# A change to a kernel

A Trainium2 kernel in Tile. Each change is traced through the code before it is run; then its result is given, and at the end why.

## The inputs

From the reference program:

~~~python
D_MODEL = 1024
BATCH = 1
SEQ = 128
DEPTH = 2
DEC_BATCH = 1
DEC_SEQ = 512
PAST_LEN = 128
GRID_W = 64
EPS = 1e-6
GATE_FLOOR = 1e-30
GDN_HEADS = 4
GDN_DK = 64
GDN_DV = 64
GDN_CONV = 5
GDN_CHUNK = 64
GDN_QK = GDN_HEADS * GDN_DK
GDN_W = GDN_HEADS * GDN_DV
GDN_CONV_CH = 2 * GDN_QK + GDN_W
HG_HEADS = 4
HG_DK = 64
HG_DV = 64
HG_CHUNK = 64
HG_QK = HG_HEADS * HG_DK
HG_W = HG_HEADS * HG_DV
MLA_HEADS = 4
MLA_Q_RANK = 384
MLA_KV_RANK = 256
MLA_NOPE = 128
MLA_ROPE = 64
MLA_DV = 128
MLA_QK = MLA_NOPE + MLA_ROPE
MLA_W = MLA_HEADS * MLA_DV
ROPE_BASE = 10000.0
Q_BLOCK = 128
MIX_W = GDN_W + HG_W + MLA_W
IN_SIZES = (GDN_QK, GDN_QK, GDN_W, GDN_W, 2 * GDN_HEADS, 2 * GDN_HEADS,
            HG_QK, HG_W, 2 * HG_QK, HG_W,
            MLA_Q_RANK, MLA_KV_RANK, MLA_ROPE)
IN_DIM = sum(IN_SIZES)
D_FF = -(-8 * D_MODEL // (3 * 256)) * 256
kernel_name = 'hybrid_gdn_hgrn2_mla_diffusion_step'
F32 = jnp.float32
~~~

The reference program's inputs, by name, type and shape:

~~~text
x_prompt: float32 [1, 128, 1024]
x_sample: float32 [1, 512, 1024]
cache_mla_ckv: float32 [1, 2, 128, 256]
cache_mla_krope: float32 [1, 2, 128, 64]
state_gdn: float32 [1, 2, 2, 4, 64, 64]
state_hgrn: float32 [1, 2, 2, 4, 64, 64]
c: float32 [1, 1024]
c_ctx: float32 [1024]
w_ada: float32 [2, 1024, 6144]
b_ada: float32 [2, 6144]
g_pre_mix: float32 [2, 1024]
g_post_mix: float32 [2, 1024]
g_pre_ffn: float32 [2, 1024]
g_post_ffn: float32 [2, 1024]
w_in: float32 [2, 1024, 3024]
w_out: float32 [2, 1024, 1024]
gdn_conv_w: float32 [2, 768, 5]
gdn_a_log: float32 [2, 2, 4]
gdn_dt_bias: float32 [2, 2, 4]
gdn_norm_w: float32 [2, 64]
hgrn_lb: float32 [2, 256]
hgrn_norm_w: float32 [2, 64]
mla_q_norm_w: float32 [2, 384]
mla_w_uq: float32 [2, 384, 768]
mla_kv_norm_w: float32 [2, 256]
mla_w_ukv: float32 [2, 256, 1024]
w_ffn_in: float32 [2, 1024, 5632]
w_ffn_out: float32 [2, 2816, 1024]
~~~

## The kernel

This version passes the check below. Parts that the changes do not touch are left out, as marked.

~~~python
import math
from contextlib import ExitStack
import numpy as np
import concourse.bass as bass
import concourse.tile as tile
from concourse import mybir
F32 = mybir.dt.float32
F32R = mybir.dt.float32r
U32 = mybir.dt.uint32
AF = mybir.ActivationFunctionType
ALU = mybir.AluOpType
AX = mybir.AxisListType
L = 2
D = 1024
KD = 8
TS, TP, TC = 512, 128, 128
NT = TS + TP
HALF = NT // 2
NC = NT // 64
NCS = TS // 64
NFF = 22
EPS = 1e-6
FLOOR = 1e-30
HALVES = ((0, HALF), (HALF, NT), (HALF, TS), (TS, NT))
SEGS = (((0, HALF, 0),), ((HALF, TS, 0), (TS, NT, 1)), ((HALF, TS, 0),), ((TS, NT, 1),))
BASE = (0, HALF, HALF, HALF)
WHOLE = tuple(enumerate(HALVES[:2]))
def local(piece):
    a, b = HALVES[piece]
    return slice(a - BASE[piece], b - BASE[piece])
QSCALE = 192 ** -0.5
HP = (slice(0, 64), slice(64, 128))
BUFS = {"h": 8, "r": 12, "w0": 7, "w1": 7}
NRAW = 3
WK = 4
WPRI = 20000
GPRI = 8000
ORDER = "g0 g1 i0|2*e0 i1+L0|2*m0+e1 P0|f0 a0|m1+f1"
ALAG, BLAG = 3, 1
NSP, NFILL, NPACE = 6, 8, 8
AD0, AD1 = 7, 7
SPRI = 5000
NKEEP = 6
GR = (1, 2), (1, 2)
MPRI = 8000
HPRI = 0
KPRI = 0
CPRI = 8000
T_Q, T_K, T_V, T_Z = 0, 1, 2, 3
W_AB = 8
FIRST = ((W_AB, ("g0", "g1")), (T_Z, ("g0", "g1")))
W_HG = 9
W_CQ = 19
W_CKV = 22
N_WIN = 24
V_GPM, V_GOM, V_GPF, V_GOF, V_BADA = 0, 8, 16, 24, 32
V_CONV, V_GNW, V_HNW, V_QNW, V_KNW = 80, 110, 111, 112, 115
V_ALOG, V_DT = 117, 121
NVEC = 125
C_ID, C_OBD, C_L, C_U, C_GM, C_LU = 0, 128, 256, 512, 640, 1024
C_SEL, C_PERM, C_DUP = 1152, 1168, 1296
NCST = 1552
def shape_constants():
# ... lines 64 to 67 left out
    c[:, C_ID:C_ID + 128] = np.eye(128)
    c[:, C_OBD:C_OBD + 128] = same
    c[:, C_L:C_L + 128] = same & (t[:, None] > t[None, :])
    c[:, C_L + 128:C_L + 256] = same & (t[:, None] < t[None, :])
    i = np.arange(64)
    c[:, C_U:C_U + 64] = t[:, None] <= i[None, :]
    c[:, C_U + 64:C_U + 128] = t[:, None] >= i[None, :]
    r, q = t[:, None], i[None, :]
    c[:, C_GM:C_GM + 64] = r == q
    for n, b in enumerate((2, 4, 8, 16, 32)):
        blk = (r // (2 * b)) == (q // (2 * b))
        lo = blk & ((r // b) % 2 == 1) & ((q // b) % 2 == 0)
# ... lines 80 to 96 left out
def rope_tables():
    rows = TS // 64
    row = np.repeat(np.arange(rows, dtype=np.float32), 64)
    col = np.tile(np.arange(64, dtype=np.float32), rows)
# ... lines 101 to 106 left out
    st = sn[:, f // 32, f % 16].T * np.where((f // 16) % 2 == 0, -1.0, 1.0)[:, None]
# ... lines 108 to 111 left out
def gview(arr, g):
    return arr[:, g, 0:NCS] if g < 2 else arr[:, :, NCS:NC]
def pview(t, g):
    if g < 2:
        return t.rearrange("p (c t) -> p c t", t=64)
    return t[:, 0:256].rearrange("p (d c t) -> p d c t", d=2, t=64)
def flat3(ap):
    return ap.rearrange("p c t -> p (c t)")
def all_mask(m):
    return m.unsqueeze(2).to_broadcast([128, 2, NC, 64])
def all_scal(s):
    return s.unsqueeze(3).to_broadcast([128, 2, NC, 64])
def units(g):
    if g < 2:
        return [(g, c, c * 64) for c in range(NCS)]
    return [(d, NCS + c, (d * 2 + c) * 64) for d in range(2) for c in range(NC - NCS)]
def two(ap, i0, i1):
    st = i1 - i0
    if st > 0:
        return ap[:, i0:i1 + 1:st]
    return ap[:, i0:(i1 - 1 if i1 > 0 else None):st]
class Builder:
    def __init__(self, ctx, tc, I, O, dbg=None):
        self.tc, self.nc, self.I, self.O = tc, tc.nc, I, O
        self.dbg = dbg
        mk = lambda n, **k: ctx.enter_context(tc.tile_pool(name=n, bufs=1, **k))
        self.cp = mk("const")
        self.rp = mk("region")
        self.wp = mk("weights")
        self.sp = mk("small")
        self.pp = mk("psum", space=bass.MemoryType.PSUM)
        self.dp = mk("dram", space=bass.MemoryType.DRAM)
# ... lines 144 to 146 left out
    def nm(self, s):
        self.uid += 1
        return f"{s}_{self.uid}"
    def blk(self, shape, dt=F32, tag=None):
        tag = tag or self.btag
        return self.rp.tile(list(shape), dt, tag=tag, name=self.nm(tag), bufs=BUFS[tag])
    def use(self, ptag, btag):
        self.ptag, self.btag = ptag, btag
    def small(self, tag, shape, bufs=1, dt=F32):
        return self.sp.tile(shape, dt, tag=tag, name=self.nm(tag), bufs=bufs)
    def ps(self, shape=(128, 512), tag=None):
        tag = tag or self.ptag
        if tag == "g":
            self.alt = 1 - getattr(self, "alt", 0)
            tag = f"g{self.alt}"
        return self.pp.tile(list(shape), F32, tag=tag, name=self.nm("m"), bufs=2)
    def tap(self, name, ap):
        if self.dbg is not None:
            self.dbg(self.nc, name, ap)
    def setup(self):
        nc, I = self.nc, self.I
        nc.scalar.preload_act_table_set("natural_log_exp_and_others")
        ct = self.small("ct", [128, KD, 2])
        nc.sync.dma_start(out=ct, in_=I["cT"])
        self.cst = self.cp.tile([128, NCST], F32, name="cst")
        nc.sync.dma_start(out=self.cst[:, 0:C_OBD], in_=I["cst"][:, 0:C_OBD])
        self.vec = self.cp.tile([128, L, NVEC], F32, name="vec")
        nc.sync.dma_start(out=self.vec, in_=I["vecs"])
        c = self.cst
        self.ident = c[:, C_ID:C_ID + 128]
        self.obd = c[:, C_OBD:C_OBD + 128]
        self.Lm = c[:, C_L:C_L + 256].rearrange("p (d j) -> p d j", d=2)
        self.U = c[:, C_U:C_U + 128].rearrange("p (d j) -> p d j", d=2)
        self.GM = c[:, C_GM:C_GM + 384].rearrange("p (b j) -> p b j", b=6)
        self.lo16, self.up16 = c[:, C_LU:C_LU + 64], c[:, C_LU + 64:C_LU + 128]
        self.sel = c[:, C_SEL:C_SEL + 16].rearrange("p (h j) -> p h j", h=2)
        self.perm = c[:, C_PERM:C_PERM + 128]
        self.dup = c[:, C_DUP:C_DUP + 256].rearrange("p (r j) -> p r j", r=2)
        self.onesD = self.cp.tile([128, 128], F32, name="onesD")
        nc.vector.memset(self.onesD, 1.0 / D)
        self.epst = self.cp.tile([128, 1], F32, name="epst")
        nc.vector.memset(self.epst, EPS)
        self.onet = self.cp.tile([128, 1], F32, name="onet")
        nc.vector.memset(self.onet, 1.0)
        self.drP = [self.dp.tile([8, 2 * NC, 16, 16], F32, name=f"drP{i}") for i in range(2)]
        self.drT = [self.dp.tile([8, 2 * NC, 16, 16], F32, name=f"drT{i}") for i in range(2)]
        self.xd = [self.dp.tile([128, KD, NT], F32, name=f"xd{i}") for i in range(3)]
        self.mods, self.mod = {}, {}
        e = self.small("ce", [128, KD, 2])
        nc.scalar.activation(e, ct, AF.Exp, scale=-1.0)
        nc.vector.tensor_scalar_add(e, e, 1.0)
        nc.vector.reciprocal(e, e)
        self.sc = self.cp.tile([128, KD, 32], F32, name="silu_c")
        nc.vector.memset(self.sc, 0.0)
        nc.vector.tensor_tensor(out=self.sc[:, :, 0:2], in0=ct, in1=e, op=ALU.mult)
        lb = self.small("lbe", [128, L, 2])
        nc.sync.dma_start(out=lb, in_=I["lb"])
        mxl = self.small("lbm", [128, 2])
        nc.vector.tensor_tensor(out=mxl, in0=lb[:, 0], in1=lb[:, 1], op=ALU.max)
        for l in range(L):
            nc.vector.tensor_tensor(out=lb[:, l], in0=lb[:, l], in1=mxl, op=ALU.subtract)
        nc.scalar.activation(lb, lb, AF.Exp)
        sm = self.small("lbs", [128, 2])
        nc.vector.tensor_tensor(out=sm, in0=lb[:, 0], in1=lb[:, 1], op=ALU.add)
        nc.vector.reciprocal(sm, sm)
        self.lb = self.cp.tile([128, L, 2], F32, name="lbounds")
        self.lb1 = self.cp.tile([128, L, 2], F32, name="lbounds1")
        g = self.small("lbg", [128, L, 2])
        for l in range(L):
            nc.vector.tensor_tensor(out=g[:, l], in0=lb[:, l], in1=sm, op=ALU.mult)
# ... lines 217 to 220 left out
    def ada(self, l, groups, tag, btag, depth):
# ... lines 222 to 224 left out
        if l not in self.mods:
            self.mods[l] = self.small("mods", [128, 48, 2], bufs=2)
        mods = self.mods[l]
        for ng in groups:
# ... lines 229 to 239 left out
            unit += 1
            nc.scalar.activation(row, acc, AF.Copy)
            tp = self.ps(tag=tag)
            for b in range(4):
# ... lines 244 to 249 left out
                                        in1=bv.unsqueeze(2).to_broadcast([128, 4, 2]), op=ALU.add)
            self.ada_end(l, ng)
    def start(self, xs, tag, btag, depth):
        nc, I = self.nc, self.I
        ring = [self.blk([128, 2, 512], tag=btag) for _ in range(depth)]
        unit = 0
        bada = self.vec[:, 0, V_BADA:V_BADA + 16].rearrange("p (q f b) -> p q f b", q=2, f=2)
        gpm = self.vec[:, 0, V_GPM:V_GPM + 8].rearrange("p (f b) -> p f b", f=2)
        h = [(self.wide("h", F32R), self.wide("h", F32R)) for _ in range(2)]
        for f in range(2):
            acc = self.ps((64, 512), tag)
            for k in range(KD):
                for q in range(2):
                    raw = ring[unit // 2 % depth][:, unit % 2]
                    unit += 1
                    nc.sync.dma_start(out=raw, in_=I["w_ada"][0, 0, k, f + 2 * q])
                    nc.tensor.matmul(acc[32 * q:32 * q + 32, :], lhsT=self.sc[:, k, :], rhs=raw,
                                     start=(k == 0), stop=(k == KD - 1), tile_position=(0, 32 * q))
            row = self.small("row", [64, 512], bufs=1)
            nc.scalar.activation(row, acc, AF.Copy)
            tp = self.ps((128, 4, 2, 32), tag)
            for b in range(4):
                nc.tensor.transpose(tp[:, b].rearrange("p q r -> p (q r)"), row[:, b * 128:(b + 1) * 128], self.ident[0:64, 0:64])
            md = self.small("md", [128, 2, 4, 2], bufs=2)
            for q in range(2):
                nc.vector.tensor_tensor(out=md[:, q], in0=tp[:, :, q, 0:2],
                                        in1=bada[:, q, f].unsqueeze(2).to_broadcast([128, 4, 2]), op=ALU.add)
            G = self.small("mg", [128, 4, 2], bufs=2)
            nc.vector.tensor_scalar_add(G, md[:, 1], 1.0)
            nc.vector.tensor_tensor(out=G, in0=G, in1=gpm[:, f].unsqueeze(2).to_broadcast([128, 4, 2]), op=ALU.mult)
            for s in range(2):
                self.modulate(xs[s], h[s], G, md[:, 0], s, f * 4)
        nc.sync.dma_start(out=self.cst[:, C_OBD:], in_=I["cst"][:, C_OBD:])
        return h
    def ada_end(self, l, ng):
        nc = self.nc
        mods = self.mods[l]
        def gv(off):
            return self.vec[:, l, off:off + 8].unsqueeze(2).to_broadcast([128, 8, 2])
        def gain(nme, sc, off):
            t = self.small(nme, [128, 8, 2], bufs=2)
            nc.vector.tensor_scalar_add(t, sc, 1.0)
            nc.vector.tensor_tensor(out=t, in0=t, in1=gv(off), op=ALU.mult)
            return t
        def gate(nme, gt, off):
            t = self.small(nme, [128, 8, 2], bufs=2)
            nc.vector.tensor_tensor(out=t, in0=gt, in1=gv(off), op=ALU.mult)
            return t
        m = self.mod.setdefault(l, {})
        if ng == 0:
            m["sh1"] = mods[:, 0:8]
            m["G1"] = gain("G1", mods[:, 8:16], V_GPM)
        if ng == 1:
            m["sh2"] = mods[:, 24:32]
            m["P1"] = gate("P1", mods[:, 16:24], V_GOM)
        if ng == 2:
            m["G2"] = gain("G2", mods[:, 32:40], V_GPF)
            m["P2"] = gate("P2", mods[:, 40:48], V_GOF)
    def after(self, inst, earlier):
        dep = mybir.DependencyInfo(mybir.DependencyClass.NoSync, mybir.DependencyReason.DATA)
        self.tc.add_manual_dep(inst.ins, earlier.ins.name, dep, reason="activation table order")
    def rstd_from(self, dst, src, scale=1.0):
        nc = self.nc
        ln = nc.scalar.activation(dst, src, AF.Ln, bias=self.epst, scale=scale)
        if self.table is not None:
            self.after(ln, self.table)
            self.table = None
        nc.scalar.activation(dst, dst, AF.Exp, scale=-0.5)
    def stat(self, btag):
        return self.blk([128, 4, HALF], tag=btag)
    def stat_add(self, st, src, k, sl=slice(0, HALF)):
        nc = self.nc
        t = st[:, 1 + k % 2, sl] if k else st[:, 0, sl]
        nc.scalar.activation(t, src, AF.Square)
        if k:
            nc.vector.tensor_tensor(out=st[:, 0, sl], in0=st[:, 0, sl], in1=t, op=ALU.add)
    def stat_end(self, st, tag, sl=slice(0, HALF)):
        ps = self.ps((128, sl.stop - sl.start), tag)
        self.nc.tensor.matmul(ps, lhsT=self.onesD, rhs=st[:, 0, sl], start=True, stop=True)
        rs = st[:, 3, sl]
        self.rstd_from(rs, ps)
        return rs
    def wide(self, btag, dt=F32):
        ts = [self.blk([128, 4, HALF], dt, btag) for _ in range(2)]
        return lambda k: ts[k // 4][:, k % 4]
    def x_load(self, src, half, btag):
        a, b = HALVES[half]
        ts = [self.blk([128, 4, HALF], tag=btag) for _ in range(2)]
        for g in range(2):
            self.nc.sync.dma_start(out=ts[g], in_=src[:, 4 * g:4 * g + 4, a:b])
        return ts, (lambda k: ts[k // 4][:, k % 4])
    def x_store(self, dst, half, ts):
        a, b = HALVES[half]
        for g in range(2):
            self.nc.sync.dma_start(out=dst[:, 4 * g:4 * g + 4, a:b], in_=ts[g])
    def unit(self, x, half, tag, btag):
        st = self.stat(btag)
        for k in range(KD):
            self.stat_add(st, x(k), k)
        rs = self.stat_end(st, tag)
        for k in range(KD):
            self.nc.vector.tensor_tensor(out=x(k), in0=x(k), in1=rs, op=ALU.mult)
    def modulate(self, x, h, G, sh, half, k0):
        nc = self.nc
        h0 = HALVES[half][0]
        for i in range(4):
            xk, hk, lk = x(k0 + i), h[0](k0 + i), h[1](k0 + i)
            for (a, b, s) in SEGS[half]:
                v, hi = xk[:, a - h0:b - h0], hk[:, a - h0:b - h0]
                nc.scalar.activation(hi, v, AF.Identity, bias=sh[:, i, s:s + 1], scale=G[:, i, s:s + 1])
                nc.vector.tensor_scalar(out=v, in0=v, scalar1=G[:, i, s:s + 1], scalar2=sh[:, i, s:s + 1], op0=ALU.mult, op1=ALU.add)
            nc.vector.tensor_tensor(out=lk, in0=xk, in1=hk.bitcast(F32), op=ALU.subtract)
    def norm_mod(self, x, st, G, sh, half, tag):
# ... lines 363 to 366 left out
        for k in range(KD):
            u = self.small("u", [128, HALF], bufs=2)
            for (a, b, s) in SEGS[half]:
                a, b = a - h0, b - h0
# ... lines 371 to 379 left out
    def post_norm(self, x, y, st, P, piece, tag, nxt=None):
        nc = self.nc
        sl = local(piece)
        rs = self.stat_end(st, tag, sl)
        for k in range(KD):
            for (a, b, s) in SEGS[piece]:
                v = y(k)[:, a - BASE[piece]:b - BASE[piece]]
                nc.vector.scalar_tensor_tensor(out=v, in0=v, scalar=P[:, k, s:s + 1], in1=st[:, 3, a - BASE[piece]:b - BASE[piece]],
                                               op0=ALU.mult, op1=ALU.mult)
            nc.vector.tensor_tensor(out=x(k)[:, sl], in0=x(k)[:, sl], in1=y(k)[:, sl], op=ALU.add)
            if nxt is not None:
                self.stat_add(nxt, x(k), k)
    def split(self, hi, lo, src):
        self.nc.scalar.activation(hi, src, AF.Copy)
        self.nc.vector.tensor_tensor(out=lo, in0=src, in1=hi.bitcast(F32), op=ALU.subtract)
    def weights(self, dram, nk, keep=None, again=False):
        nc = self.nc
        with self.tc.high_priority(offset=WPRI):
            raw = self.wp.tile([128, WK * 128], F32, tag="raw", name=self.nm("raw"), bufs=NRAW)
            wh = self.wp.tile([128, WK, 128], F32R, tag="wh", name=self.nm("wh"), bufs=2)
            wl = keep if keep is not None else self.wp.tile([128, WK, 128], F32R, tag="wl", name=self.nm("wl"), bufs=2)
            r3 = raw.rearrange("p (k n) -> p k n", n=128)
            nc.sync.dma_start(out=r3[:, :nk], in_=dram)
            if again:
                nc.scalar.activation(wh[:, :nk], r3[:, :nk], AF.Copy)
            else:
                self.split(wh[:, :nk], wl[:, :nk], r3[:, :nk])
        return wh, wl
    def gemm_acc(self, ps, dram, rhs, nk, k0, keep=None, again=False):
        n = min(WK, nk - k0)
        wh, wl = self.weights(dram[:, k0:k0 + n], n, None if keep is None else keep[:, k0:k0 + n], again)
        for k in range(n):
            kk = k0 + k
            for i, (w, e) in enumerate(((wh, 0), (wh, 1), (wl, 0))):
                for h in ps:
                    self.nc.tensor.matmul(ps[h], lhsT=w[:, k], rhs=rhs(e, kk, h),
                                          start=(kk == 0 and i == 0), stop=(kk == nk - 1 and i == 2))
    def gemm_ps(self, halves, tags=("g0", "g1")):
        return {h: self.pp.tile([128, HALVES[h][1] - HALVES[h][0]], F32, tag=tags[h % 2], name=self.nm("g"), bufs=2) for h in halves}
    def gemm(self, dram, rhs, nk, halves=(0, 1), keep=None, again=False):
        ps = self.gemm_ps(halves)
        for k0 in range(0, nk, WK):
            self.gemm_acc(ps, dram, rhs, nk, k0, keep, again)
        return ps
    def out(self, ps, dst):
        for h, p in ps.items():
            a, b = HALVES[h]
            self.nc.scalar.activation(dst[:, a:b], p, AF.Copy)
    def log_sigmoid(self, dst, src, t):
        nc = self.nc
        nc.scalar.activation(t, src, AF.Abs)
        nc.scalar.activation(t, t, AF.Exp, scale=-1.0)
        nc.scalar.activation(t, t, AF.Ln, bias=self.onet)
        nc.vector.scalar_tensor_tensor(out=dst, in0=src, scalar=0.0, in1=t, op0=ALU.min, op1=ALU.subtract)
    def gates(self, l, ps):
        nc = self.nc
        mkab = self.mkab
        for h, (a, b) in WHOLE:
            nc.scalar.activation(mkab[0:80, a:b], ps[h][0:80], AF.Copy)
        ab = self.ps((128, NC, 8))
        for c in range(NC):
            for hp in range(2):
                nc.tensor.matmul(ab[hp * 64:hp * 64 + 64, c], lhsT=mkab[64:80, c * 64:c * 64 + 64],
                                 rhs=self.sel[64:80, hp], start=True, stop=True)
        abv = ab.rearrange("p c (y n) -> p y n c", y=2)
        def bc(ap):
            return ap.unsqueeze(2).to_broadcast([128, 4, NC])
        xa = self.small("ga_x", [128, 2, 4, NC])
        nc.vector.tensor_tensor(out=xa[:, 0], in0=abv[:, 0], in1=bc(self.vec[:, l, V_DT:V_DT + 4]), op=ALU.add)
        nc.vector.tensor_scalar_mul(xa[:, 1], abv[:, 1], -1.0)
        t = self.small("ga_t", [128, 2, 4, NC])
        nc.scalar.activation(t, xa, AF.Abs)
        nc.scalar.activation(t, t, AF.Exp, scale=-1.0)
        nc.scalar.activation(t, t, AF.Ln, bias=self.onet)
        nc.vector.scalar_tensor_tensor(out=t, in0=xa, scalar=0.0, in1=t, op0=ALU.max, op1=ALU.add)
        beta = self.small("beta", [128, 4, NC])
        nc.scalar.activation(beta, t[:, 1], AF.Exp, scale=-1.0)
        na = self.small("ga_n", [128, 4])
        nc.scalar.activation(na, self.vec[:, l, V_ALOG:V_ALOG + 4], AF.Exp)
        nc.vector.tensor_scalar_mul(na, na, -1.0)
        g = self.small("gates", [128, 4, NC])
        nc.vector.tensor_tensor(out=g, in0=t[:, 0], in1=bc(na), op=ALU.mult)
        cg = self.ps((128, 3, 4, NC))
        for d in range(2):
            for pr in range(2):
                u = pr * 2 + d
                nc.tensor.matmul(cg[:, 0, u], lhsT=self.Lm[:, d], rhs=g[:, u], start=True, stop=True)
                nc.tensor.matmul(cg[:, 2, u], lhsT=self.Lm[:, 1 - d], rhs=g[:, u], start=True, stop=True)
        nc.tensor.matmul(cg[:, 1].rearrange("p n c -> p (n c)"), lhsT=self.obd, rhs=g.rearrange("p n c -> p (n c)"),
                         start=True, stop=True)
        eg = self.small("eg", [128, 3, 4, NC])
        nc.vector.tensor_tensor(out=eg[:, 2], in0=cg[:, 2], in1=g, op=ALU.add)
        nc.scalar.activation(eg[:, 0:2], cg[:, 0:2], AF.Exp)
        nc.scalar.activation(eg[:, 2], eg[:, 2], AF.Exp)
        nc.vector.tensor_scalar_mul(eg[:, 2], eg[:, 2], -1.0)
        nc.vector.tensor_tensor(out=eg[:, 0], in0=eg[:, 0], in1=beta, op=ALU.mult)
        self.g, self.beta, self.btail, self.egl, self.ngc = g, beta, eg[:, 0], eg[:, 1], eg[:, 2]
        self.tap(f"g{l}", g)
        self.tap(f"beta{l}", beta)
    def conv(self, l, ps, j, cb, acc):
        nc = self.nc
        for a in (0, TS + 2, NT + 4):
            nc.gpsimd.memset(cb[:, a:a + 2], 0.0)
        nc.scalar.activation(cb[:, 2:2 + HALF], ps[0], AF.Copy)
        nc.scalar.activation(cb[:, 2 + HALF:2 + TS], ps[1][:, 0:TS - HALF], AF.Copy)
        nc.scalar.activation(cb[:, 4 + TS:4 + NT], ps[1][:, TS - HALF:HALF], AF.Copy)
        w = lambda i: self.vec[:, l, V_CONV + j * 5 + i:V_CONV + j * 5 + i + 1]
        nc.vector.tensor_scalar_mul(acc, cb[:, 0:NT + 2], w(0))
        for i in range(1, 5):
            nc.vector.scalar_tensor_tensor(out=acc, in0=cb[:, i:i + NT + 2], scalar=w(i), in1=acc, op0=ALU.mult, op1=ALU.add)
    def token_major(self, srcs, dsts):
        nc = self.nc
        n = len(srcs)
        jobs = [(w, i) for w in range(n) for i in range(NCS // 2)] + [(w, NCS // 2) for w in range(n)]
        e = 0
        while jobs:
            w0, i0 = jobs[0]
            if i0 < NCS // 2:
                cur, jobs = jobs[:4], jobs[4:]
            else:
                cur, jobs = jobs, []
            t = self.ps((128, len(cur), 128))
            for k, (w, i) in enumerate(cur):
                nc.tensor.transpose(t[:, k], srcs[w](i), self.ident)
            for cp in range(2):
                for hp in range(2):
                    s = t[cp * 64:cp * 64 + 64, :, hp * 64:hp * 64 + 64]
                    if i0 < NCS // 2:
                        outs = [(dsts[w0][hp * 64:hp * 64 + 64, cp:NCS:2], s)]
                    else:
                        outs = [(dsts[w][hp * 64:hp * 64 + 64, NCS + cp], s[:, k]) for k, (w, i) in enumerate(cur)]
                    for o_, s_ in outs:
                        e += 1
                        if e % 3:
                            nc.scalar.activation(o_, s_, AF.Copy)
                        else:
                            nc.vector.tensor_copy(o_, s_)
    def gdn_raw(self, l, pr, inp, KQ, VT):
        nc = self.nc
        segs = ((0, TS, 0), (TS, NT, 2))
        for j in (T_Z, T_K, T_Q, T_V):
# ... lines 521 to 524 left out
                    self.log_sigmoid(z, ps[h], VT[:, 0, a:b])
                    nc.scalar.activation(z, z, AF.Exp)
                    nc.vector.tensor_tensor(out=z, in0=z, in1=ps[h], op=ALU.mult)
                continue
            cb = self.blk([128, NT + 6])
            acc = self.blk([128, NT + 2])
            e = cb[:, 0:NT + 2]
            self.conv(l, ps, j * 2 + pr, cb, acc)
            self.log_sigmoid(e, acc, e)
            nc.scalar.activation(e, e, AF.Exp)
            if j == T_V:
                for a, b, o in segs:
                    nc.vector.tensor_tensor(out=VT[:, 0, a:b], in0=acc[:, a + o:b + o], in1=e[:, a + o:b + o], op=ALU.mult)
                continue
            nc.vector.tensor_tensor(out=acc, in0=acc, in1=e, op=ALU.mult)
            nc.scalar.activation(e, acc, AF.Square)
            for a, b, o in segs:
                ss = self.ps((128, b - a))
                nc.tensor.matmul(ss, lhsT=self.obd, rhs=e[:, a + o:b + o], start=True, stop=True)
                self.rstd_from(e[:, a + o:b + o], ss)
                c0, c1 = a // 64, b // 64
                nc.vector.scalar_tensor_tensor(
                    out=KQ[:, 1 - j, c0:c1], in0=acc[:, a + o:b + o].rearrange("p (c t) -> p c t", t=64),
                    scalar=0.125 if j == T_Q else 1.0, in1=e[:, a + o:b + o].rearrange("p (c t) -> p c t", t=64),
                    op0=ALU.mult, op1=ALU.mult)
        self.tap(f"KQ{l}{pr}", KQ)
    def gdn_main(self, l, pr, KQ, VT):
        nc = self.nc
        u0 = pr * 2
        flat = lambda ap: ap.rearrange("p d c t -> p (d c t)")
        beta, btail, egl, ngc, g = (ap[:, u0:u0 + 2] for ap in (self.beta, self.btail, self.egl, self.ngc, self.g))
        E = self.blk([128, 2, NC, 64])
        EG = self.blk([128, 2, NC, 64])
        gU = self.blk([128, 2, NC, 64])
        nc.vector.tensor_tensor(out=gU, in0=all_mask(self.U), in1=all_scal(g), op=ALU.mult)
        for gi in range(3):
            for which, dst in ((0, E), (1, EG)):
                t = self.ps()
                if gi < 2:
                    r = gU[:, gi, 0:NCS].rearrange("p c t -> p (c t)")
                    nc.tensor.matmul(t, lhsT=self.Lm[:, gi] if which == 0 else self.obd, rhs=r, start=True, stop=True)
                elif which == 0:
                    for d in range(2):
                        nc.tensor.matmul(t[:, d * 128:d * 128 + 128], lhsT=self.Lm[:, d],
                                         rhs=gU[:, d, NCS:].rearrange("p c t -> p (c t)"), start=True, stop=True)
                else:
                    nc.tensor.matmul(pview(t, 2), lhsT=self.obd, rhs=gU[:, :, NCS:], start=True, stop=True)
                nc.scalar.activation(gview(dst, gi), pview(t, gi), AF.Exp)
        P = self.blk([128, 2, NC, 64])
        nc.vector.tensor_tensor(out=P, in0=E, in1=all_scal(beta), op=ALU.mult)
        nc.vector.tensor_tensor(out=E, in0=E, in1=all_mask(self.U), op=ALU.mult)
        for c0 in range(0, NC, 4):
            n = min(4, NC - c0)
            t = self.ps((128, n, 2, 64))
            for c in range(n):
                for h in HP:
                    nc.tensor.matmul(t[h, c], lhsT=KQ[h, 0, c0 + c], rhs=KQ[h, :, c0 + c], start=True, stop=True)
            for w, dst in ((0, P), (1, E)):
                for d in range(2):
                    o = dst[:, d, c0:c0 + n]
                    nc.vector.tensor_tensor(out=o, in0=o, in1=t[:, :, w], op=ALU.mult)
        att = E
        self.tap(f"P{l}{pr}", P)
        self.tap(f"att{l}{pr}", att)
        drP, drT = self.drP[pr], self.drT[pr]
        for gp in range(8):
            b = gp % 4
            nc.sync.dma_start(out=drP[gp].rearrange("u j i -> j u i"),
                              in_=P[gp * 16:gp * 16 + 16].rearrange("p d c t -> p (d c) t")[:, :, b * 16:b * 16 + 16])
        lanes = self.blk([128, 2, 2, 16, 16])
        LN, W = lanes[:80, 0], lanes[:80, 1]
        lanes2 = self.blk([128, 2, 2, 16, 16])
        A = lanes2[:80, 0]
        lane_io = lambda dr, d: dr[:, d * NC:d * NC + NC].rearrange("g c j i -> g c (j i)")
        for d in range(2):
            nc.sync.dma_start(out=LN[:, d].rearrange("p j i -> p (j i)"), in_=lane_io(drP, d))
        X = self.blk([128, 2, NC, 64])
        nc.gpsimd.memset(X, 0.0)
        nc.gpsimd.memset(W, 0.0)
        nc.gpsimd.memset(W.rearrange("p d r s -> p d (r s)")[:, :, ::17], 1.0)
# ... lines 605 to 619 left out
        K_, V = KQ[:, 1], VT[:, 0].rearrange("p (c t) -> p c t", t=64)
        self.token_major([lambda i: KQ[:, 0, 2 * i:2 * i + 2].rearrange("p c t -> p (c t)"), lambda i: VT[:, 0, i * 128:i * 128 + 128]], [K_, V])
        QD = EG
        PZ = self.blk([128, 2, NC, 64])
# ... lines 624 to 627 left out
        Y = self.blk([128, 2, NC, 64])
        nc.vector.transpose(flat(Y), flat(X))
        TR = self.blk([128, 2, NC, 64])
        fs_ = lambda ap, w: ap.rearrange("p c (b f i) -> p (c b) f i", b=2, f=2)[:, :, w]
        for w in range(2):
            nc.vector.tensor_copy(fs_(TR[:, 0], w), fs_((X[:, 0], Y[:, 1])[w], w))
            nc.vector.tensor_copy(fs_(TR[:, 1], w), fs_((X[:, 1], Y[:, 0])[w], w))
        grp = ((0, NCS), (NCS, NC))
        for a, b in grp:
            t = self.ps((128, b - a, 64))
            for c in range(a, b):
                for h in HP:
                    nc.tensor.matmul(t[h, c - a], lhsT=Pc[h, c], rhs=TR[h, 0, c], start=True, stop=True)
            nc.scalar.activation(Z[:, a:b], t, AF.Copy, scale=-1.0)
            t = self.ps((128, b - a, 64))
            for c in range(a, b):
                for h in HP:
                    nc.tensor.matmul(t[h, c - a], lhsT=TR[h, 1, c], rhs=Z[h, c], start=True, stop=True)
            nc.vector.copy_predicated(X[:, 0, a:b], msk(self.lo16, b - a).bitcast(U32), t)
            nc.vector.copy_predicated(Y[:, 1, a:b], msk(self.up16, b - a).bitcast(U32), t)
        T0, T1 = X[:, 0], Y[:, 1]
        R = self.blk([128, 2, NC, 64])
# ... lines 650 to 652 left out
        for c in range(NC):
            for b in (0, 64):
                lo, up = slice(b, b + 32), slice(b + 32, b + 64)
                nc.tensor.matmul(t[up, c], lhsT=P[lo, 0, c, 32:64], rhs=T0[lo, c, 0:32], start=True, stop=True)
                nc.tensor.matmul(t[lo, c], lhsT=P[up, 1, c, 0:32], rhs=T1[up, c, 32:64], start=True, stop=True)
        Ws = Z[:, :, 0:32]
        nc.scalar.activation(Ws, t, AF.Copy)
        t = self.ps((128, NC, 32))
        for c in range(NC):
            for b in (0, 64):
                lo, up = slice(b, b + 32), slice(b + 32, b + 64)
                nc.tensor.matmul(t[lo, c], lhsT=Ws[up, c], rhs=R[up, 0, c, 32:64], start=True, stop=True)
                nc.tensor.matmul(t[up, c], lhsT=Ws[lo, c], rhs=R[lo, 1, c, 0:32], start=True, stop=True)
        for b in (0, 64):
            lo, up = slice(b, b + 32), slice(b + 32, b + 64)
            nc.vector.tensor_scalar_mul(R[lo, 0, :, 32:64], t[lo], -1.0)
            nc.scalar.activation(R[up, 1, :, 0:32], t[up], AF.Copy, scale=-1.0)
        self.tap(f"R{l}{pr}", R)
        SH = self.blk([128, 2, NC, 64])
        VN = self.blk([128, 2, NC, 64])
# ... lines 673 to 676 left out
        bc2 = lambda ap: ap.unsqueeze(2).to_broadcast([128, 2, 64])
        nc.sync.dma_start(out=two(SHf, 0, NC + NCS - 1), in_=self.I["gst"][l, :, :, pr])
        nc.vector.memset(two(SHf, NCS, 2 * NC - 1), 0.0)
        for step in range(NCS):
            for c0, n in ((0, NCS), (NCS, NC - NCS)):
                if step >= n:
                    continue
# ... lines 684 to 687 left out
                for d in range(2):
                    for h in HP:
                        nc.tensor.matmul(ks[h, d], lhsT=KQ[h, 0, cs[d]], rhs=SH[h, d, cs[d]], start=True, stop=True)
                r = self.small(f"st_r{pr}", [128, 2, 64], bufs=1)
                for d in range(2):
                    nc.vector.scalar_tensor_tensor(out=r[:, d], in0=ks[:, d], scalar=ngc[:, d, cs[d]:cs[d] + 1], in1=V[:, cs[d]],
                                                   op0=ALU.mult, op1=ALU.add)
                xx = self.ps((128, 2, 64))
                for d in range(2):
                    for h in HP:
                        nc.tensor.matmul(xx[h, d], lhsT=R[h, d, cs[d]], rhs=r[h, d], start=True, stop=True)
                if not (last and c0 == 0):
                    vt = self.small(f"st_v{pr}", [128, 2, 64], bufs=1)
                    nc.vector.tensor_tensor(out=vt, in0=xx, in1=bc2(two(bt, i0, i1)), op=ALU.mult)
                nc.vector.tensor_tensor(out=two(VNf, i0, i1), in0=xx, in1=bc2(two(bf, i0, i1)), op=ALU.mult)
                if last and c0 == 0:
                    continue
                ds = self.ps((128, 2, 64))
                for d in range(2):
                    for h in HP:
                        nc.tensor.matmul(ds[h, d], lhsT=K_[h, cs[d]], rhs=vt[h, d], start=True, stop=True)
                if last:
                    sto = self.small("stout", [128, 2, 64], bufs=2)
                for d in range(2):
                    dst = sto[:, d] if last else SH[:, d, cs[d] + 1 - 2 * d]
# ... lines 713 to 717 left out
    def mix_out(self, dst, terms):
        nc = self.nc
        for c0, c1 in ((0, NCS), (NCS, NC)):
            n = c1 - c0
            ot = self.ps((128, n * 64))
            for c in range(c0, c1):
                for h in HP:
                    o = ot[h, (c - c0) * 64:(c - c0) * 64 + 64]
                    ts = terms(h, c)
                    for i, (a, b) in enumerate(ts):
                        nc.tensor.matmul(o, lhsT=a, rhs=b, start=(i == 0), stop=(i == len(ts) - 1))
                yield
            nc.scalar.activation(dst[:, c0 * 64:c1 * 64], ot, AF.Copy)
    def hgrn_raw(self, l, pr, inp, st, halves):
        nc = self.nc
# ... lines 733 to 740 left out
        for half in halves:
            a, b = HALVES[half]
            u = self.small("u", [128, HALF], bufs=2)
            self.log_sigmoid(gate[:, a:b], ps[half], u)
            nc.scalar.activation(gate[:, a:b], gate[:, a:b], AF.Exp)
    def hgrn_main(self, l, pr, qv, f):
        nc = self.nc
        Q, VT = qv[:, 0], qv[:, 1]
        lb, lb1 = self.lb[:, l, pr:pr + 1], self.lb1[:, l, pr:pr + 1]
        grp = ((0, NCS), (NCS, NC))
        QP = self.blk([128, 2, NT])
        KS = self.blk([128, 2, NT])
# ... lines 753 to 758 left out
        nc.scalar.activation(f, f, AF.Exp)
        nc.scalar.activation(KS, KS, AF.Copy, scale=lb1)
        nc.scalar.activation(f, f, AF.Identity, scale=lb1, bias=lb)
        nc.vector.tensor_scalar_max(f, f, FLOOR)
        AV = self.blk([128, 2, NC, 64])
        att, VK = AV[:, 0], AV[:, 1]
        KT = self.blk([128, 2, NC, 64])
        self.token_major([lambda i: VT[:, i * 128:i * 128 + 128]], [VK])
        def halves_of(t, c, h, b):
            v = t[h, 0, c * 64:c * 64 + 64]
            return bass.AP(v.tensor, v.offset, [[v.ap[0][0], 64], [2 * b, 32 // b], [NT + b, 2], [1, b]])
        def merge(lhs, rhs, mask):
            for a, b in grp:
                t = self.ps((128, b - a, 64))
                for c in range(a, b):
                    for h in HP:
                        o = t[h, c - a]
                        r = rhs(c, h)
                        if len(r.shape) > 2:
                            o = o.rearrange("p (n s b) -> p n s b", n=r.shape[1], s=2)
                        nc.tensor.matmul(o, lhsT=lhs(c, h), rhs=r, start=True, stop=True)
                if mask is None:
                    nc.scalar.activation(att[:, a:b], t, AF.Copy)
                else:
                    nc.vector.copy_predicated(att[:, a:b], mask.unsqueeze(1).to_broadcast([128, b - a, 64]).bitcast(U32), t)
# ... lines 784 to 798 left out
        for bi in range(6):
            b = 1 << bi
            KM = pair[:, 1 - bi % 2]
            for s in range(2):
                nc.scalar.activation(sides(KM, b)[s], sides(KS[:, s], b)[s], AF.Copy)
            merge(lambda c, h: KM[h, cc(c)], lambda c, h: halves_of(QP, c, h, b), None if bi == 0 else self.GM[:, bi])
            if bi == 0:
                merge(lambda c, h: kd[h, cc(c)], lambda c, h: Q[h, cc(c)], self.GM[:, 0])
            T = prod[b]
# ... lines 808 to 817 left out
        SH = self.blk([128, 2, NC, 64])
        SHf = SH.rearrange("p d c t -> p (d c) t")
        nc.sync.dma_start(out=two(SHf, 0, NC + NCS - 1), in_=self.I["hst"][l, :, :, pr])
        nc.vector.memset(two(SHf, NCS, 2 * NC - 1), 0.0)
        sto = self.small("stout", [128, 2, 64], bufs=2)
        for gi in range(3):
            kv = self.ps()
            for d, c, k in units(gi):
                for h in HP:
                    nc.tensor.matmul(kv[h, k:k + 64], lhsT=KT[h, d, c], rhs=VK[h, c], start=True, stop=True)
            us = units(gi)
            for d in ((gi,) if gi < 2 else (0, 1)):
                seq = [u for u in us if u[0] == d]
                if d == 1:
                    seq = seq[::-1]
                for n, (_, c, k) in enumerate(seq):
                    last = n == len(seq) - 1
                    if last and gi < 2:
                        continue
                    dst = sto[:, d] if last else SH[:, d, c + (1 if d == 0 else -1)]
# ... lines 838 to 842 left out
    def finish_mixer(self, o, g, nw, btag):
# ... lines 844 to 847 left out
        for h, (a, b) in WHOLE:
            ss = self.ps((128, HALF))
            nc.tensor.matmul(ss, lhsT=self.obd, rhs=work[:, a:b], start=True, stop=True)
            self.rstd_from(work[:, a:b], ss, scale=1.0 / 64)
        nc.vector.scalar_tensor_tensor(out=o, in0=o, scalar=nw, in1=work, op0=ALU.mult, op1=ALU.mult)
        nc.vector.tensor_tensor(out=o, in0=o, in1=g, op=ALU.mult)
        self.split(mix[:, 0], mix[:, 1], o)
        return mix
    def rms_tiles(self, l, raw, off, ss):
        nc = self.nc
        n = len(raw)
        for a, b in HALVES[:2]:
            ps = self.ps((128, HALF), "g")
            nc.tensor.matmul(ps, lhsT=self.onesD, rhs=ss[:, a:b], start=True, stop=True)
            rs = ss[:, a:b]
            self.rstd_from(rs, ps, scale=float(D) / (n * 128))
            for k in range(n):
                nc.vector.scalar_tensor_tensor(out=raw[k][:, a:b], in0=raw[k][:, a:b], scalar=self.vec[:, l, off + k:off + k + 1],
                                               in1=rs, op0=ALU.mult, op1=ALU.mult)
    def mla_raw(self, l, ml, inp, sums):
        nc = self.nc
        for raw, w0, off, ss in ((ml[0], W_CKV, V_KNW, sums[:, 0]), (ml[1], W_CQ, V_QNW, sums[:, 1])):
            for k, dst in enumerate(raw):
                ps = inp(w0 + k)
                with self.tc.high_priority(offset=MPRI):
                    self.out(ps, dst)
                    for h, (a, b) in WHOLE:
                        if k == 0:
                            nc.scalar.activation(ss[:, a:b], dst[:, a:b], AF.Square)
                            continue
                        sq = self.small("su", [128, HALF], bufs=2)
                        nc.scalar.activation(sq, dst[:, a:b], AF.Square)
                        nc.vector.tensor_tensor(out=ss[:, a:b], in0=ss[:, a:b], in1=sq, op=ALU.add)
# ... lines 881 to 883 left out
    def mla_proj(self, l, ckv, cq):
        nc = self.nc
        I = self.I
# ... lines 887 to 894 left out
        cxh = self.blk([128, 2, 2, TC + TP], F32R, "r")
        self.split(cxh[:, 0, :, 0:TC], cxh[:, 1, :, 0:TC], cx)
        for k in range(2):
            with self.tc.high_priority(offset=CPRI):
                self.split(ch[k][:, 0], ch[k][:, 1], ckv[k][:, 0:TS])
            with self.tc.high_priority(offset=CPRI):
                self.split(cxh[:, 0, k, TC:], cxh[:, 1, k, TC:], ckv[k][:, TS:NT])
        ko = TS + TC
        kraw = self.blk([128, ko + TP + TS])
        t = kraw[:, ko + TP:]
        kraw = kraw[:, 0:ko + TP]
        for w in range(2):
            for a, b in ((0, TS), (TS, NT)):
                if w == 1 and a == TS:
                    continue
                ps = self.ps((128, b - a))
                nc.tensor.matmul(ps, lhsT=self.dup[0:64, w], rhs=self.mkab[0:64, a:b], start=True, stop=True)
                if a == TS:
                    nc.scalar.activation(kraw[:, ko:], ps, AF.Copy)
                elif w == 0:
                    nc.vector.tensor_tensor(out=kraw[:, 0:TS], in0=rope[:, 0], in1=ps, op=ALU.mult)
                else:
# ... lines 917 to 920 left out
        V = [self.blk([128, 2, 512], tag="r") for j in range(3)]
# ... lines 922 to 924 left out
        with self.tc.high_priority(offset=CPRI):
            self.split(kr[0], kr[1], kraw)
        qh = [self.blk([128, 2, NT], F32R) for _ in range(3)]
        for k in range(3):
            with self.tc.high_priority(offset=CPRI):
                self.split(qh[k][:, 0], qh[k][:, 1], cq[k])
        for h in range(4):
            wh, wl = self.weights(I["w_uk"][l, h], 2)
            ps = [self.pp.tile([128, n], F32, tag=f"g{j}", name=self.nm("g"), bufs=2) for j, n in enumerate((TS, TC + TP))]
            for k in range(2):
                for i, (w, e) in enumerate(((wh, 0), (wh, 1), (wl, 0))):
                    st, sp = (k == 0 and i == 0), (k == 1 and i == 2)
                    nc.tensor.matmul(ps[0], lhsT=w[:, k], rhs=ch[k][:, e], start=st, stop=sp)
                    nc.tensor.matmul(ps[1], lhsT=w[:, k], rhs=cxh[:, e, k], start=st, stop=sp)
            with self.tc.high_priority(offset=KPRI):
                self.split(kn[h][:, 0, 0:TS], kn[h][:, 1, 0:TS], ps[0])
                self.split(kn[h][:, 0, TS:], kn[h][:, 1, TS:], ps[1][:, 0:TC])
                self.split(knp[0][:, h], knp[1][:, h], ps[1][:, TC:])
            yield
        wv = [self.weights(I["w_uv"][l, k].rearrange("p (k n) -> p k n", n=128), WK) for k in range(2)]
        wvh, wvl = ([w[e].rearrange("p k n -> p (k n)") for w in wv] for e in range(2))
        for kt in range(6):
            ps = self.pp.tile([128, 512], F32, tag=f"g{kt % 2}", name=self.nm("g"), bufs=2)
            for k in range(2):
                if kt >= 4:
                    a = [cxh[:, e, k, (kt - 4) * 128:(kt - 3) * 128] for e in range(2)]
                else:
                    a = [ch[k][:, e, kt * 128:kt * 128 + 128] for e in range(2)]
                for i, (x_, w) in enumerate(((a[0], wvh), (a[1], wvh), (a[0], wvl))):
                    nc.tensor.matmul(ps, lhsT=x_, rhs=w[k], start=(k == 0 and i == 0), stop=(k == 1 and i == 2))
            with self.tc.high_priority(offset=KPRI):
# ... lines 956 to 982 left out
    def attention(self, l, state, mix, heads):
# ... lines 984 to 987 left out
        def scores(i, h, qt):
# ... lines 989 to 991 left out
            P = ring["P"][:, i % 2]
# ... lines 993 to 1021 left out
        def spread(i, h, qt, P):
            if i % 2 == 0:
                ring["T"] = self.blk([128, 2, NT], tag="h")
            PT = ring["T"][:, i % 2]
# ... lines 1026 to 1063 left out
    def silu_mul(self, fs, pa, pb):
        nc = self.nc
        for h in pa:
            a, b = HALVES[h]
            u = self.small("su", [128, HALF], bufs=2)
            self.last_silu = nc.scalar.activation(u, pa[h], AF.Silu)
            nc.vector.tensor_tensor(out=u, in0=u, in1=pb[h], op=ALU.mult)
            self.split(fs[:, 0, a:b], fs[:, 1, a:b], u)
    def chain(self, job, steps):
        pace, names = job.split("*") if "*" in job else ("1", job)
        def run():
            for x in names.split("+"):
                g = steps[x[0]](int(x[1]))
                if g is not None:
                    yield from g
        return int(pace), run()
    def together(self, jobs):
        runs = [[n, g, (self.ptag, self.btag)] for n, g in jobs]
        while runs:
            for r in list(runs):
                self.use(*r[2])
                for _ in range(r[0]):
                    if next(r[1], runs) is runs:
                        runs.remove(r)
                        break
                r[2] = (self.ptag, self.btag)
    def layer(self, l, h):
# ... lines 1091 to 1114 left out
        terms, gd, mix, st, mb = [None] * 4, [None] * 2, [None] * 8, [None, None], []
        def gdn(pr):
            self.use(f"c{pr}", f"w{pr}")
            gd[pr] = (rb([128, 2, NC, 64]), rb([128, 2, NT]))
            self.gdn_raw(l, pr, inp, *gd[pr])
            if pr == 0:
                fill(100)
            terms[pr] = self.gdn_main(l, pr, *gd[pr])
        def gdn_end(pr):
            self.use(f"c{pr}", f"w{pr}")
            KQ, VT = gd[pr]
            yield from self.mix_out(VT[:, 0], terms[pr])
            mix[pr] = self.finish_mixer(VT[:, 0], VT[:, 1], self.vec[:, l, V_GNW:V_GNW + 1], f"w{pr}")
        def mla_in():
            r = mb or [rb([128, 2, NT]) for _ in range(2)]
            st[0] = [r[0][:, 0], r[0][:, 1]], [r[1][:, 0], r[1][:, 1], r2[:, 0]]
            yield from self.mla_raw(l, st[0], inp, rb([128, 2, NT]))
        def mla():
            self.use("g", "h")
            st[1] = yield from self.mla_proj(l, *st[0])
        def hgrn_in(pr):
            if hs[pr] is None:
                if hg[0] is None:
                    hg[0] = rb([128, 2, NT])
                hs[pr] = (rb([128, 2, NT]), rb([128, 2, NT]), hg[0][:, pr])
                if not mb:
                    mb.extend(rb([128, 2, NT]) for _ in range(2))
                yield from self.hgrn_raw(l, pr, inp, hs[pr], (0, 1))
            else:
                yield from self.hgrn_raw(l, pr, inp, hs[pr], (1,))
        def hgrn(pr):
            self.use(f"c{pr}", f"w{pr}")
            terms[2 + pr] = yield from self.hgrn_main(l, pr, hs[pr][0], hs[pr][1])
        def hgrn_end(pr):
            self.use(f"c{pr}", f"w{pr}")
            yield from self.mix_out(hs[pr][0][:, 0], terms[2 + pr])
            mix[2 + pr] = self.finish_mixer(hs[pr][0][:, 0], hs[pr][2], self.vec[:, l, V_HNW:V_HNW + 1], f"w{pr}")
# ... lines 1152 to 1217 left out
    def run(self):
        self.setup()
        xs = [self.x_load(self.I["xT"], s, "r")[1] for s in range(2)]
        for s in range(2):
            self.unit(xs[s], s, f"c{s}", "w1")
        h = self.start(xs, "c0", "w0", 7)
        for l in range(L):
            h = self.layer(l, h)
def body(tc, I, O, dbg=None):
    with ExitStack() as ctx:
        Builder(ctx, tc, I, O, dbg).run()
# ... lines 1229 to 1236 left out
    def vec(n, cols):
        return f[n].reshape(L, cols, 128).transpose(2, 0, 1)
    def dup(v):
        return np.concatenate([v, v], axis=1).T[:, :, None]
    cw = f["gdn_conv_w"].reshape(L, 6, 128, 5).transpose(2, 0, 1, 3).reshape(128, L, 30)
    def perhead(v):
        o = v.reshape(L, 2, 2, 2).transpose(3, 0, 2, 1).reshape(2, L, 4)
        return np.repeat(o, 64, axis=0)
# ... lines 1245 to 1257 left out
    def take(n, i0, n_):
        return w[:, :, off[n][0] + i0:off[n][0] + i0 + n_]
# ... lines 1260 to 1268 left out
    def tiles(m):
        l, k, n = m.shape
        return m.reshape(l, k // 128, 128, n // 128, 128).transpose(0, 3, 2, 1, 4)
# ... lines 1272 to 1284 left out
    def st(v):
        return v[0].reshape(L, 2, 2, 2, 64, 64).transpose(0, 3, 4, 1, 2, 5).reshape(L, 128, 2, 2, 64)
# ... lines 1287 to 1291 left out
_OUTS = {"yT": (128, KD, NT), "ckv": (L, 128, 2, TP), "kr": (L, 64, TP), "gst": (L, 128, 2, 2, 64), "hst": (L, 128, 2, 2, 64)}
def results(r):
    y = np.asarray(r["yT"]).transpose(2, 1, 0).reshape(NT, D)
    ckv = np.asarray(r["ckv"]).transpose(0, 3, 2, 1).reshape(1, L, TP, 256)
    kr = np.asarray(r["kr"]).transpose(0, 2, 1)[None]
    def st(v):
        return np.ascontiguousarray(np.asarray(v).reshape(L, 2, 64, 2, 2, 64).transpose(0, 3, 4, 1, 2, 5).reshape(1, L, 2, 4, 64, 64))
    return (np.ascontiguousarray(y[None, TS:]), np.ascontiguousarray(y[None, :TS]), np.ascontiguousarray(ckv),
            np.ascontiguousarray(kr), st(r["gst"]), st(r["hst"]))
def kernel(**inputs):
# ... lines 1302 to 1305 left out
    for name, a in layout(inputs).items():
        arrays[f"in_{name}_dram"] = a
        I[name] = nc.dram_tensor(f"in_{name}_dram", a.shape, mybir.dt.from_np(a.dtype), kind="ExternalInput").ap()
    for name, shape in _OUTS.items():
        O[name] = nc.dram_tensor(f"out_{name}_dram", shape, F32, kind="ExternalOutput").ap()
# ... lines 1311 to 1315 left out
~~~

## The check

Each version is built for the chip and then run in the instruction-level simulator with its race detector on. The run must end, and the outputs must be finite and agree with the reference within bounds. A version can fail by a data race, a semaphore race, a deadlock, NaN or inf, wrong values, a read of memory that it has not written, or a refusal by the build. The simulator fills memory that was never written with NaN and refuses most reads of bytes that still belong to an earlier tile. Tile gives a tile its slot at its first write; tiles of one tag take their slots in the order in which the code first writes them, while other ready work may be reordered; a deadlock over slots is found when the kernel is built.

## Change 1, to the kernel above

~~~diff
--- before.py
+++ after.py
@@ -280,6 +280,10 @@
             for s in range(2):
                 self.modulate(xs[s], h[s], G, md[:, 0], s, f * 4)
         nc.sync.dma_start(out=self.cst[:, C_OBD:], in_=I["cst"][:, C_OBD:])
+        cr = self.cp.tile([128, 384], F32R, name="cstr")
+        nc.scalar.activation(cr[:, 0:256], self.cst[:, C_L:C_L + 256], AF.Copy)
+        nc.scalar.activation(cr[:, 256:384], self.cst[:, C_OBD:C_OBD + 128], AF.Copy)
+        self.LmR, self.obdR = cr[:, 0:256].rearrange("p (d j) -> p d j", d=2), cr[:, 256:384]
         return h
     def ada_end(self, l, ng):
         nc = self.nc
@@ -473,6 +477,10 @@
         nc.scalar.activation(eg[:, 2], eg[:, 2], AF.Exp)
         nc.vector.tensor_scalar_mul(eg[:, 2], eg[:, 2], -1.0)
         nc.vector.tensor_tensor(out=eg[:, 0], in0=eg[:, 0], in1=beta, op=ALU.mult)
+        gh = self.small("gh", [128, 4, NC], dt=F32R)
+        gl = self.small("gl", [128, 4, NC], dt=F32R)
+        self.split(gh, gl, g)
+        self.g2 = gh, gl
         self.g, self.beta, self.btail, self.egl, self.ngc = g, beta, eg[:, 0], eg[:, 1], eg[:, 2]
         self.tap(f"g{l}", g)
         self.tap(f"beta{l}", beta)
@@ -555,20 +563,25 @@
         beta, btail, egl, ngc, g = (ap[:, u0:u0 + 2] for ap in (self.beta, self.btail, self.egl, self.ngc, self.g))
         E = self.blk([128, 2, NC, 64])
         EG = self.blk([128, 2, NC, 64])
-        gU = self.blk([128, 2, NC, 64])
-        nc.vector.tensor_tensor(out=gU, in0=all_mask(self.U), in1=all_scal(g), op=ALU.mult)
+        gU = []
+        for part in self.g2:
+            gU.append(self.blk([128, 2, NC, 64], F32R))
+            nc.vector.tensor_tensor(out=gU[-1], in0=all_mask(self.U), in1=all_scal(part.bitcast(F32)[:, u0:u0 + 2]), op=ALU.mult)
         for gi in range(3):
             for which, dst in ((0, E), (1, EG)):
                 t = self.ps()
-                if gi < 2:
-                    r = gU[:, gi, 0:NCS].rearrange("p c t -> p (c t)")
-                    nc.tensor.matmul(t, lhsT=self.Lm[:, gi] if which == 0 else self.obd, rhs=r, start=True, stop=True)
-                elif which == 0:
+                for i, gu in enumerate(gU):
+                    st, sp = i == 0, i == 1
+                    if gi < 2:
+                        r = gu[:, gi, 0:NCS].rearrange("p c t -> p (c t)")
+                        nc.tensor.matmul(t, lhsT=self.LmR[:, gi] if which == 0 else self.obdR, rhs=r, start=st, stop=sp)
+                    elif which == 1:
+                        nc.tensor.matmul(pview(t, 2), lhsT=self.obdR, rhs=gu[:, :, NCS:], start=st, stop=sp)
+                if gi == 2 and which == 0:
                     for d in range(2):
-                        nc.tensor.matmul(t[:, d * 128:d * 128 + 128], lhsT=self.Lm[:, d],
-                                         rhs=gU[:, d, NCS:].rearrange("p c t -> p (c t)"), start=True, stop=True)
-                else:
-                    nc.tensor.matmul(pview(t, 2), lhsT=self.obd, rhs=gU[:, :, NCS:], start=True, stop=True)
+                        for i, gu in enumerate(gU):
+                            nc.tensor.matmul(t[:, d * 128:d * 128 + 128], lhsT=self.LmR[:, d],
+                                             rhs=gu[:, d, NCS:].rearrange("p c t -> p (c t)"), start=i == 0, stop=i == 1)
                 nc.scalar.activation(gview(dst, gi), pview(t, gi), AF.Exp)
         P = self.blk([128, 2, NC, 64])
         nc.vector.tensor_tensor(out=P, in0=E, in1=all_scal(beta), op=ALU.mult)
~~~

### Trace

1. The hunks in order.
 - `start`: a const-pool tile `cr` [128, 384] F32R, two ScalarE copies out of `cst`, and the names `self.LmR` and `self.obdR`.
 - `gates`: small tiles `gh` and `gl` [128, 4, NC] F32R, a `split` of `g`, and `self.g2`.
 - `gdn_main`, masks: `gU` becomes a list of two F32R region blocks (tag w0 or w1) instead of one F32 block.
 - `gdn_main`, matmuls: each product into PSUM tile `t` becomes a two-matmul group over the hi and lo parts.

2. Constants: are the source columns loaded before the copies? `nc.sync.dma_start(out=self.cst[:, C_OBD:], in_=I["cst"][:, C_OBD:])` stands directly above them. It covers 128 to 1551. The copies read 256:512 (`C_L`) and 128:256 (`C_OBD`), both inside that range. Tile tracks the read after the write and adds the DMA wait. `cr` columns 0:256 and 256:384 fill all 384. `rearrange("p (d j) -> p d j", d=2)` gives j = 128, the same shape as `self.Lm`. The printed constants are masks of 0 and 1, so rounding to F32R leaves them exact. `run` calls `self.start` before any `layer`, so both names exist before `gdn_main` uses them.

3. Split of the gate: `gh` comes from `activation(hi, src, AF.Copy)` and `gl` from `src - hi.bitcast(F32)`. `g` was written in full by `out=g, in0=t[:, 0], in1=bc(na)`, over 128 partitions and 4 × 10 columns. `dt=F32R` is a keyword that `small` accepts. Each tile has one buffer, so could layer 1 overwrite `gh` while pair 1 of layer 0 still reads it? The layer 1 tile takes its slot only after the last reader of the old tile, the mask multiply of `gdn_main(1)`. Those readers come earlier in the program and do not depend on layer 1's gates, so there is neither a cycle nor a race.

4. Mask multiply: `part.bitcast(F32)[:, u0:u0 + 2]` is [128, 2, 10]. `all_scal` makes it [128, 2, 10, 64], as `all_mask(self.U)` is. For pair 0, u0 = 0 and units 0 and 1 are read; for pair 1, u0 = 2 and units 2 and 3. `g[:, u]` uses u = pr*2 + d, which agrees. Each value is an F32R value times 0 or 1, so the second rounding into F32R loses nothing. Both inputs are SBUF operands that start at partition 0, so the VectorE hazard of inputs in different quadrants does not arise.

5. Matmul trips.
 - gi = 0, which = 0: `r` is `gu[:, 0, 0:8]`, 512 columns, into `t` [128, 512], exactly one 2 KiB bank. i = 0 has start and no stop; i = 1 has no start and stop. The lhsT is `LmR[:, 0]`.
 - gi = 1, which = 1: lhsT is `obdR`, direction 1, same two trips.
 - gi = 2, which = 0: in the first loop neither branch fires. The block below then runs d = 0 with hi and lo into columns 0:128, followed by d = 1 into 128:256.
 - gi = 2, which = 1: `pview(t, 2)` is [128, 2, 2, 64], matched by `gu[:, :, NCS:]`.

 Every path executes, with the sum hi + lo.

6. Does the start flag of d = 1 damage d = 0 in the same bank? The Trainium skill's PSUM page says a `first_mm` matmul clears the written-bits of the whole bank in the quadrants it touches, but not the data. Group d = 0 has already received its second matmul when d = 1 begins, since the d loop is outermost and matmuls complete in program order. No later matmul accumulates on 0:128, so the cleared bits harm nothing. `pview` then reads columns 0:256, all written. The read by ScalarE follows through Tile's dependency on the bank.

7. Operand types: lhsT and rhs are both F32R in every changed matmul. Their producers are ScalarE or VectorE instructions with F32R outputs, as with the `wh`/`wl` and `mix` operands. Moving sizes are 512, 128 and 256.

8. Accuracy: hi + lo keeps `g` up to the F32R rounding of a remainder that is already small, and the mask side is exact. The sums are exponent arguments, so the change in `E` and `EG` should be tiny. `egl` and `ngc` still come from the plain fp32 product, and the mismatch is of the same small size.

9. Region slots: w0 and w1 have 7 each. Can the second `gU` block deadlock? First writes run gU[0], gU[1], E, EG, P. The live set then is 5 at most, apart from `cb` and `acc` of `gdn_raw`, whose last readers stand before `gdn_main` and need none of these slots. Once the `Exp` inputs are formed, both gU blocks are free, well before `lanes`, `lanes2` and `X`, where E, EG and P are still held. The peak is therefore not raised. Whether `ada`'s ring shares the tag at that moment is in left-out lines.

10. Space. The growth is 1536 bytes for `cr` and 320 for `gh` and `gl`, 1856 in all. Region: 34 blocks × 5120 = 174080. Weights: 7 × 2048 = 14336. Const: 6208 + 1000 + 512 + 8 + 1024 + 32, about 8784, or 8896 padded to 32 bytes. Small: setup about 256, `mods` 768, `row` 2048, `md`, `mg` and the gains 704, `u` and `su` 5120, the `gates` group about 1472, `st_r`, `st_v` and `stout` 3072, totalling 13440. The sum is 210752. Against the 208 KiB (212992 bytes) that the Trainium skill gives as approximately usable, 2240 bytes remained before and 384 remain now. Small tiles of `attention` and other left-out parts, and where `mkab` lives (possibly half of a region block), are not shown. This suspicion stays open: the true limit and the unseen tiles decide it, and nothing printed shows an overflow.

11. Neighbours: `self.table` and the `Ln`/`Exp` ordering are untouched. AF.Copy sits in every activation table set, by the skill's ScalarE page, so the added copies force no table change and cannot meet a missing entry.

12. Weighing. The data flow, accumulation flags, slots and types all close. The riskiest new access is the second start in the shared bank at gi = 2; it closes on the d-outer loop that completes each group first. The only live doubt is the 1856 bytes of SBUF against a narrow margin, which would be a build refusal. The forecast is a pass, with that refusal as the main alternative.

Verdict before the run: it passes the check (chance of passing: 77 in 100).

### Result

The version passed the check.

## Why change 1 passed

A near version read memory that it had not written, or went out of bounds:

~~~text
RuntimeError: Attempt to read data for sbuf tensor cst_75 (id: 7) accessed memory that's uninitialized
~~~

From that version to this one:

~~~diff
--- before.py
+++ after.py
@@ -181,8 +181,4 @@
         self.lo16, self.up16 = c[:, C_LU:C_LU + 64], c[:, C_LU + 64:C_LU + 128]
         self.sel = c[:, C_SEL:C_SEL + 16].rearrange("p (h j) -> p h j", h=2)
-        cr = self.cp.tile([128, 384], F32R, name="cstr")
-        nc.scalar.activation(cr[:, 0:256], c[:, C_L:C_L + 256], AF.Copy)
-        nc.scalar.activation(cr[:, 256:384], c[:, C_OBD:C_OBD + 128], AF.Copy)
-        self.LmR, self.obdR = cr[:, 0:256].rearrange("p (d j) -> p d j", d=2), cr[:, 256:384]
         self.perm = c[:, C_PERM:C_PERM + 128]
         self.dup = c[:, C_DUP:C_DUP + 256].rearrange("p (r j) -> p r j", r=2)
@@ -285,4 +281,8 @@
                 self.modulate(xs[s], h[s], G, md[:, 0], s, f * 4)
         nc.sync.dma_start(out=self.cst[:, C_OBD:], in_=I["cst"][:, C_OBD:])
+        cr = self.cp.tile([128, 384], F32R, name="cstr")
+        nc.scalar.activation(cr[:, 0:256], self.cst[:, C_L:C_L + 256], AF.Copy)
+        nc.scalar.activation(cr[:, 256:384], self.cst[:, C_OBD:C_OBD + 128], AF.Copy)
+        self.LmR, self.obdR = cr[:, 0:256].rearrange("p (d j) -> p d j", d=2), cr[:, 256:384]
         return h
     def ada_end(self, l, ng):
~~~

The easiest place to break was the point at which the rounded constants are copied. `setup` loads only `self.cst[:, 0:C_OBD]`, columns 0 to 127. Columns 128 and up arrive only with `nc.sync.dma_start(out=self.cst[:, C_OBD:], in_=I["cst"][:, C_OBD:])`, near the end of `start`. The two copies into `cr` read 256 to 511 and 128 to 255, all inside that later load, and in this version they stand after it in program order, so Tile records a read after a write and waits for the DMA.

The near version had the same two copies in `setup`, before any instruction wrote those columns. Program order then gave them no earlier writer to depend on, and the run stopped with "accessed memory that's uninitialized" on `cst_75`. The message names the tensor but not the reading instruction; the moved copies are the readers, since nothing else differs between the two versions and the fault goes when they move below the DMA.

The deciding rule comes from the code and from how Tile derives dependencies: Tile records a read after a write only for writers traced before the read. The accumulation also holds: at `gi == 2`, `which == 0`, the hi and lo matmuls of one `d` finish before the next `d` starts, so clearing the bank's written-bits, as the Trainium skill describes, loses no partial sum.

On a chip. No chip run of this version is shown, and a pass in the simulator leaves that open.

The trace in hindsight. The forecast was right. Step 2 decided it: the DMA stands "directly above them" and covers 128 to 1551, and both copies lie inside.

Step 9 holds for the blocks that `gdn_main` shows: two gU blocks with E, EG and P make five, and the later E, EG, P, `lanes`, `lanes2` and X make six, so the second gU block does not raise their peak. Other users of the tag stand in left-out lines, as the step says of `ada`'s ring. The pass settles the slots for the build.

Step 10 rested on unseen tiles; its doubt is settled, as the build accepted the space. Step 12 ranked the shared-bank start as the riskiest access; the near version shows it was the `cst` read.

To carry over. When a change adds a read of a constant tile that is loaded in pieces, check that the DMA for exactly those columns is traced before the read, not merely that the tile exists.
